# A change to a kernel

A Trainium2 kernel in raw Bass. Each change is traced through the code before it is run; then its result is given, and at the end why.

## The inputs

From the reference program:

~~~python
D_MODEL = 1024
BATCH = 1
SEQ = 256
DEPTH = 2
RET_WIDTH = D_MODEL // 2
RET_HEAD_DIM = 64
RET_HEADS = RET_WIDTH // RET_HEAD_DIM
DIFF_WIDTH = D_MODEL - RET_WIDTH
DIFF_HEAD_DIM = 64
DIFF_V_DIM = 2 * DIFF_HEAD_DIM
DIFF_HEADS = DIFF_WIDTH // DIFF_V_DIM
MIX_WIDTH = RET_WIDTH + DIFF_WIDTH
D_IN_PROJ = 4 * RET_WIDTH + 3 * DIFF_WIDTH
D_FF = -(-8 * D_MODEL // (3 * 256)) * 256
CHUNK = 128
Q_BLOCK = 128
EPS = 1e-6
MIX_WIDTH_2 = D_MODEL
GROUP_WIDTH = MIX_WIDTH_2 // 4
MIX_HEAD_DIM = 64
MIX_HEADS = MIX_WIDTH_2 // MIX_HEAD_DIM
SC_WIDTH = GROUP_WIDTH
SC_KERNEL = 3
MLA_HEADS = 4
MLA_NOPE = 64
MLA_ROPE = 32
MLA_V = GROUP_WIDTH // MLA_HEADS
MLA_Q_RANK = 256
MLA_KV_RANK = 128
ROPE_THETA = 10000.0
CF_WIDTH = GROUP_WIDTH
CF_KERNEL = 31
SWA_Q_HEADS = 4
SWA_KV_HEADS = 2
SWA_HEAD_DIM = GROUP_WIDTH // SWA_Q_HEADS
WINDOW = 128
PEER_HEADS = 8
PEER_NKEYS = 128
PEER_EXPERTS = PEER_NKEYS * PEER_NKEYS
PEER_QDIM = 256
PEER_HALF = PEER_QDIM // 2
PEER_TOPK = 16
def setup_inputs(seed=0):
    out = dict(first_inputs(seed))
    for name, value in second_inputs(seed + 1).items():
        if name != "x":
            out[name + "_2"] = value
    return out
def setup_inputs(seed=0):
    import zlib
    import numpy as np
    out = dict(_drawn_inputs(seed))
    spreads = {}
    factors = {'ret_norm_g': 3.207,
     'dq_norm_g': 3.043,
     'dk_norm_g': 2.896,
     'diff_norm_g': 2.78,
     'mla_q_norm_2': 8.0,
     'mla_kv_norm_2': 7.001,
     'cf_dw_b_2': 4.803,
     'cf_ln_g_2': 7.205,
     'cf_ln_b_2': 6.94,
     'swa_sinks_2': 8.0,
     'mix_norm_g_2': 4.957}
    for name, (base, spread) in spreads.items():
        noise = np.random.default_rng([zlib.crc32(name.encode()), seed]).standard_normal(out[name].shape)
        drawn = base * np.exp(spread * noise) if base else spread * noise
        out[name] = __import__('jax').numpy.asarray(drawn.astype(out[name].dtype))
    for name, factor in factors.items():
        out[name] = (out[name] * factor).astype(out[name].dtype)
    return out
~~~

## The kernel

This version passes the check below. Parts that the changes do not touch are left out, as marked.

~~~python
from contextlib import ExitStack
import numpy as np
import concourse.bass as bass
from concourse import mybir
F32 = mybir.dt.float32
F32R = mybir.dt.float32r
BF16 = mybir.dt.bfloat16
U32 = mybir.dt.uint32
I32 = mybir.dt.int32
ALU = mybir.AluOpType
ACT = mybir.ActivationFunctionType
AX_X = mybir.AxisListType.X
P = 128
DEPTH = 2
SEQ = 256
D = 1024
TT = SEQ // P
DT = D // P
CH = 1024
D_FF = 2816
FF_BLOCKS = D_FF // P
EPS1 = 1e-6
EPS2 = 1e-5
ALPHA = (2 * DEPTH) ** 0.25
NEG = -1e30
REPLACED = -3.0e38
PI = 3.14159250
RH = 8
DH = 4
AH = 4
# ... lines 31 to 35 left out
NK = 128
TOP = 16
QUARTERS = 4
# ... lines 39 to 45 stand in the diff
N2_OUT = N2_PRE + STASH
RUNS = ((0, JQ), (JQ, STASH - JQ), (STASH, 2 * JQ - STASH), (2 * JQ, JQ), (3 * JQ, JQ))
N2 = N2_PRE + 2 * NK
RAW1, PAIR1 = 3, 6
RAW2, PAIR2 = 4, 4
EARLY = 3
AHEAD = 2
ROT = 4
ROW1 = dict(ret_g=64, dq_g=64, dk_g=64, diff_g=128, lq=128, lk=128, dec=16, lam_init=1, out_scale=1)
ROW2 = dict(ln1_g=D, ln1_b=D, ln2_g=D, ln2_b=D, cf_g=256, cf_b=256, sinks=AH)
COL2 = dict(sc_w=2 * SC_K, cf_w=2 * CF_K, cf_bias=2, mq_g=2, mkv_g=1, mix_g=DT)
# ... lines 57 to 77 left out
def plan1():
    p = [(f"xT{i}", "dve", 0) for i in range(4)]
# ... lines 80 to 107 left out
def two_blocks_kernel(nc, x_in, pos_in, stream, col1, row1, col2, row2, small2, sub2, inv_in, out):
    r1, NR1 = spans(ROW1)
# ... lines 110 to 112 left out
    with ExitStack() as ctx:
        def sb(name, shape, dt=F32):
            return ctx.enter_context(nc.sbuf_tensor(name, shape, dt))
        def sem(name):
            return ctx.enter_context(nc.semaphore(name))
        x_res = sb("x_res", [P, TT, D])
# ... lines 119 to 126 left out
        iota_k = sb("iota_k", [P, NK])
        iota_b = sb("iota_b", [P, NK, 2], BF16)
        rel = sb("rel", [P, 3 * P])
        after = sb("after", [P, 3 * P])
        before = sb("before", [P, 3 * P])
        absd = sb("absd", [P, 3 * P])
        causal = sb("causal", [P, 3 * P])
        window = sb("window", [P, AH, 3 * P])
# ... lines 135 to 142 left out
        col1_sb = sb("col1_sb", [P, 2 * DT])
        row2_sb = sb("row2_sb", [P, NR2])
        row1_sb = row2_sb[:, 0:NR1]
# ... lines 146 to 150 left out
        one_i = sb("one_i", [P, 2, GROUP // 2, NK, 2], BF16)
# ... lines 152 to 171 left out
        xn = carve(TT, D)
        rqkT = carve(8, SEQ)
        ret = rqkT[:, 0:4, :].rearrange("p k t -> p (k t)").rearrange("p (t c) -> p t c", t=TT)
        rv = carve(TT, 512)
        rgate = carve(TT, 512)
        dqk = carve(TT, 2, 512)
        dv = carve(TT, 512)
# ... lines 179 to 184 stand in the diff
        sq = prob[:, 0:2].rearrange("p k m c -> p k (m c)")
        attn = carve(4, SEQ)
        mix = xn
        st1 = carve(456)
        ss_x, std_x, rstd_x = st1[:, 0:2], st1[:, 2:4], st1[:, 4:6]
        ss_r, std_r, rstd_r = (st1[:, 256 + 16 * k:272 + 16 * k].rearrange("p (t g) -> p t g", t=TT) for k in range(3))
# ... lines 191 to 207 left out
        mix2 = carve(TT, D)
        hpre = mix2
# ... lines 210 to 263 left out
        stash = [gates[:, 1].rearrange("p t j -> p (t j)").rearrange("p (b t) -> p b t", t=SEQ),
                 w_split[:, PAIR2:2 * RING - PAIR2, :].rearrange("p k c -> p (k c)").bitcast(F32).rearrange(
# ... lines 266 to 285 left out
        ps = ctx.enter_context(nc.psum_tensor("ps", [P, 8, 512], F32))
        acc = [ps[:, i, :] for i in range(4)]
        const_ready = sem("const_ready")
# ... lines 289 to 294 stand in the diff
        arrived = {n: sem(f"{n}_arrived") for n in ("pe", "act", "dve", "pool")}
        w_ready = [sem(f"w_ready{i}") for i in range(max(RAW1, RAW2))]
        first = sem("layer_first")
        entered = {n: sem(f"{n}_entered") for n in ("pe", "act", "dve", "pool")}
        par_ready = sem("par_ready")
        late_ready = sem("late_ready")
        hi_ready = sem("hi_ready")
        lo_ready = sem("lo_ready")
# ... lines 303 to 316 left out
        decay_ready = sem("decay_ready")
        lam_ready = sem("lam_ready")
# ... lines 319 to 324 stand in the diff
        attn_ready = sem("attn_ready")
        hid_full = sem("hid_full")
# ... lines 327 to 340 left out
        banks1, banks2 = plan1(), plan2()
        def bank(banks, name):
            return ps[:, 4 + banks.index[name] % ROT, :]
        def open_bank(pe, banks, name):
            i = banks.index[name]
            if i >= ROT:
                who, n = banks.nth[banks.plan[i - ROT][0]]
                pe.wait_ge(emptied[who], n)
            return bank(banks, name)
        def take_bank(eng, banks, name):
            eng.wait_ge(bank_full, banks.index[name] + 1)
            return bank(banks, name)
        def after_emptied(eng, banks, name):
            who, n = banks.nth[name]
            eng.wait_ge(emptied[who], n)
        class Steps:
            def __init__(self, eng, s):
                self.eng, self.s, self.n = eng, s, 0
            def __call__(self, ins):
                ins.then_inc(self.s, 1)
                self.n += 1
            def settle(self):
                self.eng.wait_ge(self.s, self.n)
        def enter_layer(eng, name, n):
            eng.wait_ge(opened, n)
            eng.sem_inc(entered[name], 1)
        def leave_layer(eng, name, s, n):
            eng.wait_ge(s, n)
            eng.sem_inc(arrived[name], 1)
        block = ctx.enter_context(nc.Block())
        @block.sync
        def _(sp):
            def load(c, slot):
                sp.dma_start(raw[:, slot, :], stream[c]).then_inc(w_ready[slot], 16)
            def load_layer(base, n, slots, params, late):
                for dst, src in params:
                    sp.dma_start(dst, src).then_inc(par_ready, 16)
                head = slots + n % slots
                for c in range(EARLY, head):
                    if c >= slots:
                        sp.wait_ge(lo_ready, c - slots + 1)
                    load(base + c, c % slots)
                    if c == slots - 1:
                        for dst, src in late:
                            sp.dma_start(dst, src).then_inc(late_ready, 16)
                with sp.Fori(0, (n - head) // slots) as i:
                    for k in range(slots):
                        sp.wait_ge(lo_ready, i * slots + (head + k - slots + 1))
                        load(base + i * slots + (head + k), (head + k) % slots)
            def load_early(base):
                for c in range(EARLY):
                    load(base + c, c)
            def turn(n, chunks, following):
                sp.wait_ge(hi_ready, chunks)
                sp.wait_ge(lo_ready, chunks)
# ... lines 396 to 398 left out
                if following is not None:
# ... lines 400 to 406 left out
            sp.dma_start(x_res[:], x_in.rearrange("(t p) d -> p t d", p=P)).then_inc(x_loaded, 16)
# ... lines 408 to 413 left out
            with sp.Fori(0, DEPTH) as l:
                load_layer(l * N1, N1, RAW1, ((col1_sb[:], col1[l]), (row1_sb, row1[l].partition_broadcast(P))), ())
                turn(l + 1, N1, l * N1 + N1)
            def layer2(l, following):
                load_layer(l * N2 + DEPTH * N1, N2, RAW2, ((col2_sb[:], col2[l]), (row2_sb[:], row2[l].partition_broadcast(P))),
                           ((small_sb, small2[l]), (sub_sb, sub2[l])))
                turn(l + (1 + DEPTH), N2, following)
            with sp.Fori(0, DEPTH - 1) as l:
                layer2(l, l * N2 + (DEPTH * N1 + N2))
            layer2(DEPTH - 1, None)
            sp.dma_start(out.rearrange("(t p) d -> p t d", p=P), x_res[:]).then_inc(out_done, 16)
            sp.wait_ge(out_done, 16)
# ... lines 426 to 459 stand in the diff
                        pool.wait_ge(w_used, c - pairs + 1)
# ... lines 461 to 484 stand in the diff
                    self.c += 1
                    return w_hi[slot], w_lo[slot]
                def mm(self, o, lhsT, rhs, start, stop, signal=None):
                    ins = nc.tensor.matmul(o, lhsT, rhs, start=start, stop=stop)
                    if signal is not None:
                        ins.then_inc(signal, 1)
                    elif self.owed:
                        ins.then_inc(w_used, self.owed)
                        self.owed = 0
# ... lines 494 to 497 left out
                    return self.mm(o, a[1], b[0], False, stop, signal)
            def part(pair, *at):
# ... lines 500 to 506 stand in the diff
                        pe.wait_ge(rows_ready, rows + t + 1)
                    for i in range(4):
                        for k in range(2):
                            f = 2 * i + k
                            ins = nc.tensor.transpose(bs[i][:, k * SEQ + t * P:k * SEQ + (t + 1) * P],
# ... lines 512 to 528 stand in the diff
                            end = d == DT - 1
                            w.mm3(outs[t], part(hT, ALL, d, slice(t * P, (t + 1) * P)), part(ww, ALL, k), d == 0, end,
                                  signal if end else None)
                    w.owed += 1
            def hidden_blocks(w, n, ups, unroll, done, begin, finish, beside=None):
                per = ups + 1
                base = w.c
                def chunk(at, i):
                    pe.wait_ge(lo_ready, i * (unroll * per) + (base + at + 1))
                    slot = (base + at) % w.slots
                    return w_hi[slot], w_lo[slot]
                def way_in(at, i, parity, owed):
                    o = ps[:, 4 + parity, :]
                    for k in range(ups):
                        ww = [x.rearrange("p (d c) -> p d c", d=DT) for x in chunk(at + k, i)]
# ... lines 544 to 549 stand in the diff
                    ww = chunk(at, i)
                    pe.wait_ge(hidw_ready, i * unroll + (done + u + 1))
                    w.owed += owed
                    for t in range(TT):
                        for c in range(2):
                            end = t == TT - 1 and c == 1
                            w.mm3(acc[2 * t + c], (hidw_hi[:, parity, t * P:(t + 1) * P], hidw_lo[:, parity, t * P:(t + 1) * P]),
                                  part(ww, ALL, slice(c * 512, (c + 1) * 512)), start, stop,
                                  None if not end else out_full if stop else w_used)
                def one_pass(i, is_first=False, is_last=False):
                    for u in range(unroll):
# ... lines 561 to 564 left out
                        if beside is not None:
# ... lines 566 to 568 left out
                if ups:
                    owed, w.owed = w.owed, 0
                    way_in(0, 0, 0, owed)
                one_pass(0, is_first=True)
                with pe.Fori(1, n // unroll - 1) as i:
                    one_pass(i)
                one_pass(n // unroll - 1, is_last=True)
                w.c += n * per
# ... lines 577 to 583 stand in the diff
                        feature_block(w, b[:, k * SEQ:(k + 1) * SEQ], bank_full if k else None)
                for g in ("dq", "dk", "rv", "dv", "rg"):
                    token_group(w, [open_bank(pe, B, f"{g}{t}") for t in range(TT)], bank_full)
                def ret_scores(h):
                    b = open_bank(pe, B, f"S{h}")
                    r = slice(64 * (h % 2), 64 * (h % 2) + 64)
# ... lines 590 to 592 left out
                def ret_out(h):
                    after_emptied(pe, B, f"S{h}")
                    for t in range(TT):
                        for s in range(TT):
                            end = h == RH - 1 and t == TT - 1 and s == TT - 1
                            w.mm(acc[t][:, h * 64:(h + 1) * 64], scm[:, h % 2, s, t * P:(t + 1) * P],
                                 rv[:, s, h * 64:(h + 1) * 64], s == 0, s == TT - 1, out_full if end else None)
                after_emptied(pe, B, "qk3")
                ret_scores(0)
                after_emptied(pe, B, "rv1")
                for h in range(RH):
                    if h + 1 < RH:
# ... lines 605 to 607 left out
                for h in range(DH):
# ... lines 609 to 614 left out
                for k in range(2 * DH):
                    h, m = k // 2, k % 2
                    b = open_bank(pe, B, f"sc{k}")
                    after_emptied(pe, B, f"dT{h}")
                    r = slice(64 * m, 64 * m + 64)
# ... lines 620 to 622 left out
                def diff_out(h):
                    after_emptied(pe, B, f"aT{h}")
                    for t in range(TT):
                        for s in range(TT):
                            end = h == DH - 1 and t == TT - 1 and s == TT - 1
                            w.mm(acc[2 + t][:, h * P:(h + 1) * P], attnT[:, h % 2, s, t * P:(t + 1) * P],
                                 dv[:, s, h * P:(h + 1) * P], s == 0, s == TT - 1, out_full if end else None)
                for h in range(DH):
# ... lines 631 to 634 left out
                            ins = nc.tensor.transpose(b[:, s * SEQ + t * P:s * SEQ + (t + 1) * P],
                                                      attn[:, (TT * h + t) % 4, s * P:(s + 1) * P], ident[:])
                    ins.then_inc(bank_full, 1)
# ... lines 638 to 652 stand in the diff
                    for k in range(n):
                        feature_block(w, b[:, k * SEQ:(k + 1) * SEQ], bank_full if k == n - 1 else None)
                token_group(w, [open_bank(pe, B, f"m{t}") for t in range(TT)], bank_full)
                b = open_bank(pe, B, "kr")
                ww = [x[:, 0:DT * 32].rearrange("p (d c) -> p d c", d=DT) for x in w.take()]
                for t in range(TT):
                    for d in range(DT):
                        end = t == TT - 1 and d == DT - 1
                        w.mm3(b[:, t * 32:(t + 1) * 32], part(hT, ALL, d, slice(t * P, (t + 1) * P)), part(ww, ALL, d),
                              d == 0, d == DT - 1, bank_full if end else None)
                w.owed += 1
                after_emptied(pe, B, "swk")
                for h in range(AH):
                    b = open_bank(pe, B, f"ws{h}")
                    r = slice(64 * (h // 2), 64 * (h // 2) + 64)
# ... lines 668 to 682 left out
                uq = small_sb[:, slice(*m2["uq"])].rearrange("p (k c) -> p k c", k=2)
                after_emptied(pe, B, "cqT")
# ... lines 685 to 714 left out
                for name, src in (("scT", scy), ("cvT", cv)):
                    b = open_bank(pe, B, name)
                    for t in range(TT):
                        for k in range(2):
                            ins = nc.tensor.transpose(b[:, t * SEQ + k * P:t * SEQ + (k + 1) * P],
                                                      src[:, k, t * P:(t + 1) * P], ident[:])
                    ins.then_inc(bank_full, 1)
                pe.wait_ge(rope_ready, 1)
                for h in range(AH):
                    b = open_bank(pe, B, f"kT{h}")
                    for k, src in ((0, qtok), (1, kcat)):
                        for t in range(TT):
                            ins = nc.tensor.transpose(b[0:QK, k * SEQ + t * P:k * SEQ + (t + 1) * P],
                                                      src[:, t, h, :], ident[:])
                    ins.then_inc(bank_full, 1)
                for h in range(AH):
                    b = open_bank(pe, B, f"ms{h}")
                    after_emptied(pe, B, f"kT{h}")
                    for t in range(TT):
# ... lines 734 to 743 stand in the diff
                        feature_block(w, b[:, k * SEQ:(k + 1) * SEQ], bank_full if k else None)
                def key_scores(h):
                    b = open_bank(pe, B, f"rs{h}")
                    after_emptied(pe, B, f"q{h}")
                    for t in range(TT):
                        for k in range(2):
                            at = (2 * t + k) * NK
                            w.mm(b[:, at:at + NK], pqT[:, h % 2, k, t * P:(t + 1) * P], sub_sb[:, 2 * h + k, :],
# ... lines 752 to 768 left out
                def stash_in(b, i, free):
                    if free:
                        pe.wait_ge(hid_ready, i * 4 + (b - 1))
                    pe.wait_ge(lo_ready, i * 4 + (N2_PRE + b + 1))
                    slot = (N2_PRE + b) % w.slots
                    ww = [x.rearrange("p (d c) -> p d c", d=DT) for x in (w_hi[slot], w_lo[slot])]
                    for d in range(DT):
                        w.mm3(ps[:, 4 + b % 2, 0:SEQ], part(ww, ALL, d), part(hT, ALL, d), d == 0, d == DT - 1,
                              hid_full if d == DT - 1 else None)
                    w.owed += 1
                after_emptied(pe, B, "rs7")
# ... lines 780 to 806 left out
            pe.wait_ge(const_ready, CONSTS)
# ... lines 808 to 813 left out
        def _(act):
# ... lines 815 to 818 left out
            class Split:
                def __init__(self, raws, pairs, head):
                    self.raws, self.pairs, self.head, self.c = raws, pairs, head, 0
                def one(self, c, i=0, step=0):
                    slot = c % self.raws
                    act.wait_ge(w_ready[slot], i * (16 * step // self.raws) + 16 * (c // self.raws + 1))
                    if c >= self.pairs:
                        act.wait_ge(w_used, i * step + (c - self.pairs + 1))
                    A(w_hi[c % self.pairs], raw[:, slot, :], ACT.Copy).then_inc(hi_ready, 1)
# ... lines 828 to 867 left out
            def block1():
                B = banks1
                base = N1 - 3 * FF_BLOCKS
# ... lines 871 to 873 left out
                act.wait_ge(par_ready, 32)
                empty_transposed(B, w, "xT", col1_sb[:, 0:DT])
                A(dece, row1_sb[:, slice(*r1["dec"])], ACT.Exp).then_inc(dec_ready, 1)
# ... lines 877 to 894 left out
                for t in range(TT):
                    nc.scalar.copy(ret[:, t, :], acc[t]).then_inc(ret_copied, 1)
# ... lines 897 to 918 left out
            def block2():
# ... lines 920 to 942 left out
                act.wait_ge(par_ready, 32)
# ... lines 944 to 954 left out
                nc.scalar.copy(mix2[:, :, 0:256], b.rearrange("p (t c) -> p t c", t=TT)).then_inc(emptied["act"], 1)
# ... lines 956 to 966 left out
                A(mix2[:, :, 512:768], cvt, ACT.Silu).then_inc(cfmix_ready, 1)
# ... lines 968 to 1017 left out
                for first, n in RUNS:
# ... lines 1019 to 1025 left out
                    more = first < NK - JQ
                    if first == JQ:
                        act.wait_ge(hidw_ready, first)
                    if first < STASH:
                        def pass_on(i, ahead):
                            for u in range(4):
                                if u < ahead:
                                    w.one(N2_OUT + AHEAD + first + u, i, 4)
                                gates_before(i, u)
                        pass_on(0, 4)
                        with act.Fori(1, n // 4 - 1) as i:
# ... lines 1037 to 1045 left out
            act.wait_ge(const_ready, CONSTS)
            for n, layer, s, m in ((1, block1, hid_ready, FF_BLOCKS), (1 + DEPTH, block2, std_ready, 7)):
                with act.Fori(0, DEPTH) as l:
                    enter_layer(act, "act", l + n)
                    layer()
                    leave_layer(act, "act", s, m)
        @block.vector
        def _(dve):
# ... lines 1054 to 1060 stand in the diff
                step(V.tensor_tensor(absd[:], after[:], before[:], ALU.add))
                step.settle()
            def angles(step):
# ... lines 1064 to 1071 left out
                for t in range(TT):
                    step(V.tensor_scalar(angle, invf, pos_f[:, t:t + 1], None, ALU.mult))
                    step.settle()
                    for b in range(2):
                        r, n = turns[:, b, t, :], turn_n[:, b, t, :]
                        step(V.tensor_scalar(n, angle, float(1 / two_pi), 0.25 * b, ALU.mult, ALU.add))
                        step.settle()
                        step(V.tensor_scalar(n, n, big, None, ALU.add))
                        step.settle()
                        step(V.tensor_scalar(n, n, -big, None, ALU.add))
                        step.settle()
                        for k, c in enumerate(parts):
                            step(V.scalar_tensor_tensor(out=r, in0=n, scalar=-c, in1=angle if k == 0 else r,
                                                        op0=ALU.mult, op1=ALU.add))
                            step.settle()
                        step(V.tensor_scalar(r, r, float(np.pi / 2) * b, PI, ALU.add, ALU.min))
# ... lines 1088 to 1110 left out
            def gated(i, unroll, u, done, base, ups, value, gate, free):
                s = u % 2
                dve.wait_ge(hid_ready, i * unroll + (done + u + 1))
                if free:
                    first = isinstance(i, int) and i == 0 and u < 2
                    dve.wait_ge(w_used, base + u - 1 if first else i * (unroll * (ups + 1)) + (base + (ups + 1) * (u - 1) + ups))
# ... lines 1117 to 1125 left out
            def over(x, n):
                return x.unsqueeze(2).broadcast_to([P, x.shape[1], n])
            def under(x, g):
                return x.unsqueeze(1).broadcast_to([P, g, x.shape[1]])
            def grouped(x, g):
                return x.rearrange("p (g c) -> p g c", g=g)
# ... lines 1132 to 1143 left out
            def block1():
# ... lines 1145 to 1147 left out
                par = lambda k: row1_sb[:, slice(*r1[k])]
                norm_x(step, 1)
                dve.wait_ge(par_ready, 32)
# ... lines 1151 to 1204 left out
                def biased(k):
# ... lines 1206 to 1209 left out
                    for t in range(TT):
                        ins = V.scalar_tensor_tensor(out=prob[:, k % 4, t, :], in0=absd[:, slice_of(t)],
                                                     scalar=-(2.0 ** (-2.0 * (h + 1))), in1=b[:, t * SEQ:(t + 1) * SEQ],
                                                     op0=ALU.mult, op1=ALU.add)
                    ins.then_inc(emptied["dve"], 1)
                    after_emptied(dve, B, f"sc{k}")
                    step(V.tensor_reduce(rowmax[:, k, :], prob[:, k % 4], AX_X, ALU.max))
                    step.settle()
                    V.tensor_scalar(negmax[:, k, :], rowmax[:, k, :], -1.0, None, ALU.mult).then_inc(negmax_ready, 1)
                def difference(h):
                    dve.wait_ge(exp_ready, 2 * h + 2)
                    one, two = 2 * h, 2 * h + 1
                    step(V.reciprocal(rsum[:, one:two + 1, :], sums[:, one:two + 1, :]))
# ... lines 1223 to 1227 left out
                    slots = [(TT * h + t) % 4 for t in range(TT)]
                    for t in range(TT):
                        step(V.tensor_scalar(attn[:, slots[t], :], prob[:, two % 4, t, :], rsum[:, two, t:t + 1], None,
                                             ALU.mult))
                    step.settle()
                    for t in range(TT):
                        V.scalar_tensor_tensor(out=attn[:, slots[t], :], in0=prob[:, one % 4, t, :],
                                               scalar=rsum[:, one, t:t + 1], in1=attn[:, slots[t], :],
                                               op0=ALU.mult, op1=ALU.subtract).then_inc(attn_ready, 1)
                for h in range(DH):
                    biased(2 * h)
                    biased(2 * h + 1)
# ... lines 1240 to 1265 stand in the diff
                step.settle()
                for t in range(TT):
                    step(V.tensor_tensor(sq[:, t, :], mix[:, t, 512:D], mix[:, t, 512:D], ALU.mult))
                step.settle()
                for t in range(TT):
                    step(V.tensor_reduce(ss_d[:, t, :], grouped(sq[:, t, :], DH), AX_X, ALU.add))
                root_of(step, 4)
                step(V.reciprocal(rstd_d, std_d))
                step.settle()
                for t in range(TT):
                    x = grouped(mix[:, t, 512:D], DH)
                    step(V.tensor_tensor(x, x, over(rstd_d[:, t, :], P), ALU.mult))
                step.settle()
                for t in range(TT):
                    x = grouped(mix[:, t, 512:D], DH)
                    V.tensor_tensor(x, x, under(gd, DH), ALU.mult).then_inc(rows_ready, 1)
                empty_transposed(B, "mT", None)
                for c in range(2):
                    dve.wait_ge(out_full, 2 + TT * (c + 1))
                    for t in range(TT):
                        x = x_res[:, t, c * 512:(c + 1) * 512]
                        step(V.tensor_tensor(x, x, acc[2 * t + c], ALU.add))
                step.settle()
                norm_x(step, 5)
                empty_transposed(B, "fT", col1_sb[:, DT:2 * DT])
                base = N1 - 3 * FF_BLOCKS
                up = lambda u: ps[:, 4 + u, SEQ:2 * SEQ]
                for u in range(2):
                    gated(0, 2, u, 0, base, 2, hid[:, u, :], up(u), False)
                with dve.Fori(1, FF_BLOCKS // 2) as i:
                    for u in range(2):
                        gated(i, 2, u, 0, base, 2, hid[:, u, :], up(u), True)
                dve.wait_ge(out_full, LAST_SUMS)
                for t in range(TT):
                    for c in range(2):
                        x = x_res[:, t, c * 512:(c + 1) * 512]
                        step(V.tensor_tensor(x, x, acc[2 * t + c], ALU.add))
                return step.n
            def layer_norm(step, n, full, dst, g, b, stats, mean_var, std, rstd, signal):
                for c in range(2):
                    dve.wait_ge(out_full, full[c])
                    x = slice(c * 512, (c + 1) * 512)
                    for t in range(TT):
                        step(V.scalar_tensor_tensor(out=dst[:, t, x], in0=x_res[:, t, x], scalar=ALPHA, in1=acc[2 * t + c],
                                                    op0=ALU.mult, op1=ALU.add))
# ... lines 1311 to 1317 left out
                step(V.reciprocal(rstd, std))
                step.settle()
                for t in range(TT):
# ... lines 1321 to 1323 left out
                    ins = V.scalar_tensor_tensor(out=x_res[:, t, :], in0=dst[:, t, :], scalar=rstd[:, t:t + 1], in1=b,
                                                 op0=ALU.mult, op1=ALU.add)
                    if signal is not None:
# ... lines 1327 to 1329 left out
            def block2():
                B = banks2
                step = Steps(dve, dve_step)
                empty_transposed = Transposed()
                par = lambda k: row2_sb[:, slice(*r2[k])]
                col = lambda k: col2_sb[:, slice(*c2[k])]
# ... lines 1336 to 1341 stand in the diff
                step(V.tensor_tensor(cfu[:, :, CF_K - 1:], cfa, cfg, ALU.mult))
                after_emptied(dve, B, "scc")
# ... lines 1344 to 1346 left out
                after_emptied(dve, B, "sch")
                def conv(dst, src, taps, w, bias, some):
                    step.settle()
                    for k in some:
                        for c in range(2):
                            x, tap = src[:, c, k:k + SEQ], w[:, c * taps + k:c * taps + k + 1]
                            if k == 0:
                                step(V.tensor_scalar(dst[:, c, :], x, tap, 0.0 if bias is None else bias[:, c:c + 1],
                                                     ALU.mult, ALU.add))
                            else:
                                step(V.scalar_tensor_tensor(out=dst[:, c, :], in0=x, scalar=tap, in1=dst[:, c, :],
                                                            op0=ALU.mult, op1=ALU.add))
                        step.settle()
                conv(scy, scu, SC_K, col("sc_w"), None, range(SC_K))
                after_emptied(dve, B, "scb")
                V.tensor_tensor(scy, scy, scb, ALU.mult).then_inc(conv_ready, 1)
                conv(cv, cfu, CF_K, col("cf_w"), col("cf_bias"), range(CF_SPLIT))
                after_emptied(dve, B, "m1")
                parts = ((0, 256), (256, 384))
                for t in range(TT):
                    for k, (a, z) in enumerate(parts):
                        x = mtok[:, t, a:z]
                        step(V.tensor_tensor_reduce(out=sq2[:, t * 512 + a:t * 512 + z], in0=x, in1=x, scale=1.0 / (z - a),
                                                    scalar=0.0, op0=ALU.mult, op1=ALU.add,
                                                    accum_out=ss_m[:, 2 * t + k:2 * t + k + 1]))
                root_of(step, 1)
                step(V.reciprocal(rstd_m, std_m))
# ... lines 1374 to 1487 left out
                for t in range(TT):
                    x = grouped(mix2[:, t, 256:512], 4)
                    V.tensor_tensor(x, x, over(rstd_x2[:, t, groups[2]], 64), ALU.mult).then_inc(rows_ready, 1)
# ... lines 1491 to 1558 left out
                def onehots(n, i, step, free):
# ... lines 1560 to 1564 left out
                    pairs = lambda x: x.rearrange("p (c k) -> p c k", k=2)
# ... lines 1566 to 1605 left out
            dve.wait_ge(const_ready, CONSTS)
# ... lines 1607 to 1702 left out
~~~

## The check

Each version is built for the chip and then run in the instruction-level simulator with its race detector on. The run must end, and the outputs must be finite and agree with the reference within bounds. A version can fail by a data race, a semaphore race, a deadlock, NaN or inf, wrong values, a read of memory that it has not written, or a refusal by the build. The simulator fills memory that was never written with NaN and refuses most reads of bytes that still belong to an earlier tile.

## Change 1, to the kernel above

~~~diff
--- before.py
+++ after.py
@@ -39,7 +39,8 @@
 JQ = NK // QUARTERS
 GROUP = SEQ // JQ
 PIECES = 3
-N1 = 8 + 5 * 4 + 8 + 3 * FF_BLOCKS
+N1_MIX = 8 + 5 * 4
+N1 = N1_MIX + 8 + 3 * FF_BLOCKS
 N2_MIX = 13 + 4 + 1
 N2_PRE = N2_MIX + 8 + 16
 STASH = 48
@@ -179,6 +180,7 @@
         decay_flat = carve(RH * 3 * P)
         decay = decay_flat.rearrange("p (h c) -> p h c", h=RH)
         dqkT = decay_flat[:, 0:DH * 2 * SEQ].rearrange("p (h k t) -> p h k t", h=DH, k=2)
+        ret_sq = decay_flat[:, DH * 2 * SEQ:DH * 2 * SEQ + TT * 512].rearrange("p (t c) -> p t c", t=TT)
         scm = carve(2, TT, SEQ)
         attnT = scm
         prob = carve(4, 2, SEQ)
@@ -289,6 +291,7 @@
         x_loaded = sem("x_loaded")
         setup_in = sem("setup_in")
         rel_ready = sem("rel_ready")
+        mask_ready = sem("mask_ready")
         dist_step = sem("dist_step")
         opened = sem("opened")
         out_done = sem("out_done")
@@ -319,6 +322,10 @@
         lame_ready = sem("lame_ready")
         out_full = sem("out_full")
         ret_copied = sem("ret_copied")
+        pool_step = sem("pool_step")
+        retsq_ready = sem("retsq_ready")
+        rstd_ready = sem("rstd_ready")
+        retmix_ready = sem("retmix_ready")
         dqk_ready = sem("dqk_ready")
         negmax_ready = sem("negmax_ready")
         exp_ready = sem("exp_ready")
@@ -426,34 +433,34 @@
         @block.gpsimd
         def _(pool):
             pool.memset(ident[:], 0.0).then_inc(const_ready, 1)
-            pool.iota(iota_k[:], pattern=[[1, NK]], base=0, channel_multiplier=0,
-                      allow_small_or_imprecise_dtypes=True).then_inc(rel_ready, 1)
             pool.iota(rel[:], pattern=[[1, 3 * P]], base=-P, channel_multiplier=-1,
                       allow_small_or_imprecise_dtypes=True).then_inc(rel_ready, 1)
             pool.wait_ge(const_ready, 1)
             pool.affine_select(out=ident[:], in_=ident[:], compare_op=ALU.not_equal, fill=1.0, base=0,
                                pattern=[[-1, P]], channel_multiplier=1).then_inc(const_ready, 1)
-            pool.memset(causal[:], 0.0).then_inc(const_ready, 1)
-            pool.wait_ge(const_ready, 3)
-            pool.affine_select(out=causal[:], in_=causal[:], compare_op=ALU.is_ge, fill=NEG, base=P,
-                               pattern=[[-1, 3 * P]], channel_multiplier=1).then_inc(const_ready, 1)
-            pool.wait_ge(rel_ready, 2)
-            for h in range(AH):
-                pool.tensor_scalar(window[:, h], rel[:], 2.0 ** (-2.0 * (h + 1)), 0.0, ALU.mult,
-                                   ALU.add).then_inc(const_ready, 1)
-            pool.wait_ge(const_ready, 4 + AH)
-            for h in range(AH):
-                pool.affine_select(out=window[:, h], in_=window[:, h], compare_op=ALU.is_ge, fill=NEG, base=P,
-                                   pattern=[[-1, 3 * P]], channel_multiplier=1).then_inc(const_ready, 1)
-            pool.wait_ge(const_ready, 4 + 2 * AH)
-            for h in range(AH):
-                pool.affine_select(out=window[:, h], in_=window[:, h], compare_op=ALU.is_gt, fill=NEG, base=0,
-                                   pattern=[[1, 3 * P]], channel_multiplier=-1).then_inc(const_ready, 1)
-            pool.iota(iota_b[:], pattern=[[1, NK], [0, 2]], base=0, channel_multiplier=0,
-                      allow_small_or_imprecise_dtypes=True).then_inc(const_ready, 1)
             pool.memset(eps1[:], EPS1).then_inc(const_ready, 1)
             pool.memset(eps2[:], EPS2).then_inc(const_ready, 1)
-            def split_layer(n, raws, pairs):
+            def second_constants():
+                pool.iota(iota_k[:], pattern=[[1, NK]], base=0, channel_multiplier=0,
+                          allow_small_or_imprecise_dtypes=True).then_inc(mask_ready, 1)
+                pool.iota(iota_b[:], pattern=[[1, NK], [0, 2]], base=0, channel_multiplier=0,
+                          allow_small_or_imprecise_dtypes=True).then_inc(mask_ready, 1)
+                pool.memset(causal[:], 0.0).then_inc(mask_ready, 1)
+                pool.wait_ge(rel_ready, 1)
+                for h in range(AH):
+                    pool.tensor_scalar(window[:, h], rel[:], 2.0 ** (-2.0 * (h + 1)), 0.0, ALU.mult,
+                                       ALU.add).then_inc(mask_ready, 1)
+                pool.wait_ge(mask_ready, 3 + AH)
+                pool.affine_select(out=causal[:], in_=causal[:], compare_op=ALU.is_ge, fill=NEG, base=P,
+                                   pattern=[[-1, 3 * P]], channel_multiplier=1).then_inc(mask_ready, 1)
+                for h in range(AH):
+                    pool.affine_select(out=window[:, h], in_=window[:, h], compare_op=ALU.is_ge, fill=NEG, base=P,
+                                       pattern=[[-1, 3 * P]], channel_multiplier=1).then_inc(mask_ready, 1)
+                pool.wait_ge(mask_ready, 4 + 2 * AH)
+                for h in range(AH):
+                    pool.affine_select(out=window[:, h], in_=window[:, h], compare_op=ALU.is_gt, fill=NEG, base=0,
+                                       pattern=[[1, 3 * P]], channel_multiplier=-1).then_inc(mask_ready, 1)
+            def split_layer(n, raws, pairs, pause, between):
                 def one(c, at):
                     pool.wait_ge(hi_ready, c + 1)
                     if at >= pairs:
@@ -461,24 +468,59 @@
                     pool.tensor_tensor(w_lo[at % pairs], raw[:, at % raws, :], w_hi[at % pairs].bitcast(F32),
                                        ALU.subtract).then_inc(lo_ready, 1)
                 turn = max(raws, pairs)
-                head = turn + n % turn
+                head = max(turn, pause)
+                head += (n - head) % turn
                 for c in range(head):
+                    if between is not None and c == pause:
+                        between()
                     one(c, c)
+                if between is not None and pause == head:
+                    between()
                 with pool.Fori(0, (n - head) // turn) as i:
                     for k in range(turn):
                         one(i * turn + (head + k), head + k)
-            for n, sizes in ((1, (N1, RAW1, PAIR1)), (1 + DEPTH, (N2, RAW2, PAIR2))):
-                with pool.Fori(0, DEPTH) as l:
-                    enter_layer(pool, "pool", l + n)
-                    split_layer(*sizes)
-                    leave_layer(pool, "pool", lo_ready, sizes[0])
-        CONSTS = 4 + 3 * AH + 3
+            def retention_norm():
+                step = Steps(pool, pool_step)
+                T = pool.tensor_tensor
+                after_emptied(pool, banks1, "rg1")
+                pool.wait_ge(par_ready, 32)
+                g = row1_sb[:, slice(*r1["ret_g"])].unsqueeze(1).broadcast_to([P, RH, 64])
+                for t in range(TT):
+                    x = rgate[:, t, :].rearrange("p (h c) -> p h c", h=RH)
+                    step(T(x, x, g, ALU.mult))
+                pool.wait_ge(ret_copied, TT)
+                for t in range(TT):
+                    T(ret_sq[:, t, :], ret[:, t, :], ret[:, t, :], ALU.mult).then_inc(retsq_ready, 1)
+                pool.wait_ge(rstd_ready, 1)
+                for t in range(TT):
+                    x = ret[:, t, :].rearrange("p (h c) -> p h c", h=RH)
+                    step(T(x, x, rstd_r[:, t, :].unsqueeze(2).broadcast_to([P, RH, 64]), ALU.mult))
+                step.settle()
+                for t in range(TT):
+                    T(mix[:, t, 0:512], ret[:, t, :], rgate[:, t, :], ALU.mult).then_inc(retmix_ready, 1)
+            with pool.Fori(0, DEPTH) as l:
+                enter_layer(pool, "pool", l + 1)
+                split_layer(N1, RAW1, PAIR1, N1_MIX + AHEAD, retention_norm)
+                leave_layer(pool, "pool", lo_ready, N1)
+            second_constants()
+            with pool.Fori(0, DEPTH) as l:
+                enter_layer(pool, "pool", l + (1 + DEPTH))
+                split_layer(N2, RAW2, PAIR2, 0, None)
+                leave_layer(pool, "pool", lo_ready, N2)
+        CONSTS = 4
+        MASKS = 4 + 3 * AH
         LAST_SUMS = 2 + 2 * TT + 1
         @block.tensor
         def _(pe):
             class Stream:
                 def __init__(self, slots):
-                    self.slots, self.c, self.owed = slots, 0, 0
+                    self.slots, self.c, self.owed, self.fresh = slots, 0, 0, None
+                def rows(self, d):
+                    if self.fresh is not None and d % 2 == 0:
+                        banks, name = self.fresh
+                        after_emptied(pe, banks, f"{name}{d // 2}")
+                        if d == DT - 2:
+                            self.fresh = None
                 def take(self):
                     pe.wait_ge(lo_ready, self.c + 1)
                     slot = self.c % self.slots
@@ -500,7 +542,7 @@
                 return tuple(x[at] for x in pair)
             hT = (hT_hi, hT_lo)
             ALL = slice(None)
-            def transpose_rows(banks, name, src, rows):
+            def transpose_rows(w, banks, name, src, rows):
                 bs = [open_bank(pe, banks, f"{name}{i}") for i in range(4)]
                 for t in range(TT):
                     if rows is not None:
@@ -512,17 +554,18 @@
                                                       src[:, t, f * P:(f + 1) * P], ident[:])
                         if t == TT - 1:
                             ins.then_inc(bank_full, 1)
-                for i in range(4):
-                    after_emptied(pe, banks, f"{name}{i}")
+                w.fresh = (banks, name)
             def feature_block(w, o, signal):
                 ww = [x.rearrange("p (d c) -> p d c", d=DT) for x in w.take()]
                 for d in range(DT):
                     end = d == DT - 1
+                    w.rows(d)
                     w.mm3(o, part(ww, ALL, d), part(hT, ALL, d), d == 0, end, signal if end else None)
                 w.owed += 1
             def token_group(w, outs, signal):
                 for c in range(DT // 2):
                     ww = [x.rearrange("p (d c) -> p d c", d=2) for x in w.take()]
+                    w.rows(2 * c)
                     for t in range(TT):
                         for k in range(2):
                             d = 2 * c + k
@@ -544,6 +587,7 @@
                         w.owed += owed
                         owed = 0
                         for d in range(DT):
+                            w.rows(d)
                             w.mm3(o[:, k * SEQ:(k + 1) * SEQ], part(ww, ALL, d), part(hT, ALL, d), d == 0, d == DT - 1,
                                   None if d < DT - 1 else hid_full if k == ups - 1 else w_used)
                 def way_out(at, i, parity, u, owed, start, stop):
@@ -577,7 +621,7 @@
             def block1():
                 B = banks1
                 w = Stream(PAIR1)
-                transpose_rows(B, "xT", xn, 0)
+                transpose_rows(w, B, "xT", xn, 0)
                 for i in range(4):
                     b = open_bank(pe, B, f"qk{i}")
                     for k in range(2):
@@ -638,15 +682,17 @@
                     if h >= 1:
                         diff_out(h - 1)
                 diff_out(DH - 1)
-                transpose_rows(B, "mT", mix, TT)
+                pe.wait_ge(retmix_ready, TT)
+                transpose_rows(w, B, "mT", mix, TT)
                 for c in range(2):
                     token_group(w, [acc[2 * t + c] for t in range(TT)], out_full)
-                transpose_rows(B, "fT", xn, 2 * TT)
+                transpose_rows(w, B, "fT", xn, 2 * TT)
+                after_emptied(pe, B, "fT3")
                 hidden_blocks(w, FF_BLOCKS, 2, 2, 0, True, True)
             def block2():
                 B = banks2
                 w = Stream(PAIR2)
-                transpose_rows(B, "xT", x_res, None)
+                transpose_rows(w, B, "xT", x_res, None)
                 for name in ("cfa", "cfg", "scc", "sch", "scb", "swq", "swk"):
                     b = open_bank(pe, B, name)
                     n = 1 if name == "swk" else 2
@@ -734,10 +780,10 @@
                         w.mm(b[:, t * SEQ:(t + 1) * SEQ], qkT[0:QK, h, 0, t * P:(t + 1) * P], qkT[0:QK, h, 1, :],
                              True, True, bank_full if t else None)
                 attend(AH, "pT", lambda s, h: vtok[:, s, h, :], acc[0:2])
-                transpose_rows(B, "mT", mix2, 0)
+                transpose_rows(w, B, "mT", mix2, 0)
                 for c in range(2):
                     token_group(w, [acc[2 * t + c] for t in range(TT)], out_full)
-                transpose_rows(B, "hT", x_res, TT)
+                transpose_rows(w, B, "hT", x_res, TT)
                 def queries(h):
                     b = open_bank(pe, B, f"q{h}")
                     for k in range(2):
@@ -1054,7 +1100,7 @@
             V = nc.vector
             def setup():
                 step = Steps(dve, dist_step)
-                dve.wait_ge(rel_ready, 2)
+                dve.wait_ge(rel_ready, 1)
                 step(V.tensor_scalar(after[:], rel[:], 0.0, None, ALU.max))
                 step(V.tensor_scalar(before[:], rel[:], -1.0, 0.0, ALU.mult, ALU.max))
                 step.settle()
@@ -1240,26 +1286,11 @@
                     if h >= 1:
                         difference(h - 1)
                 difference(DH - 1)
-                dve.wait_ge(ret_copied, TT)
-                for t in range(TT):
-                    step(V.tensor_tensor(sq[:, t, :], ret[:, t, :], ret[:, t, :], ALU.mult))
-                step.settle()
-                for t in range(TT):
-                    step(V.tensor_reduce(ss_r[:, t, :], grouped(sq[:, t, :], RH), AX_X, ALU.add))
+                dve.wait_ge(retsq_ready, TT)
+                for t in range(TT):
+                    step(V.tensor_reduce(ss_r[:, t, :], grouped(ret_sq[:, t, :], RH), AX_X, ALU.add))
                 root_of(step, 3)
-                step(V.reciprocal(rstd_r, std_r))
-                step.settle()
-                after_emptied(dve, B, "rg1")
-                for t in range(TT):
-                    x = grouped(ret[:, t, :], RH)
-                    step(V.tensor_tensor(x, x, over(rstd_r[:, t, :], 64), ALU.mult))
-                step.settle()
-                for t in range(TT):
-                    x = grouped(ret[:, t, :], RH)
-                    step(V.tensor_tensor(x, x, under(par("ret_g"), RH), ALU.mult))
-                step.settle()
-                for t in range(TT):
-                    step(V.tensor_tensor(mix[:, t, 0:512], ret[:, t, :], rgate[:, t, :], ALU.mult))
+                V.reciprocal(rstd_r, std_r).then_inc(rstd_ready, 1)
                 dve.wait_ge(out_full, 2)
                 for t in range(TT):
                     step(V.tensor_copy(mix[:, t, 512:D], acc[2 + t]))
@@ -1336,6 +1367,7 @@
                 step(V.memset(cfu[:, :, 0:CF_K - 1], 0.0))
                 step(V.memset(scu[:, :, 0:SC_K - 1], 0.0))
                 empty_transposed(B, "xT", None)
+                dve.wait_ge(mask_ready, MASKS)
                 dve.wait_ge(par_ready, 32)
                 step(V.tensor_scalar(nsink, par("sinks"), -1.0, None, ALU.mult))
                 after_emptied(dve, B, "cfg")
~~~

### Trace

1. Hunks in order.
- `N1_MIX = 28` names the front of `N1`, which is still 28+8+66 = 102.
- `ret_sq` is a new view on the tail of `decay_flat`.
- New semaphores: `mask_ready` before `first`; `pool_step`, `retsq_ready`, `rstd_ready`, `retmix_ready` after it.
- Pool: set-up is cut to `ident`, `rel`, `eps1`, `eps2`; the masks move to `second_constants`; `split_layer` gains a pause; `retention_norm` is new; `CONSTS` becomes 4 and `MASKS` 16.
- PE: the waits at the end of `transpose_rows` become lazy through `w.fresh` and `w.rows`. PE also waits on `retmix_ready`.
- DVE: `rel_ready` 1, the retention norm reduced to reduce, root and reciprocal, and a `mask_ready` wait in `block2`.

2. Constants. `const_ready` goes memset `ident` 1, select 2, `eps1` 3, `eps2` 4, which equals `CONSTS`. The wait for 1 precedes the other three increments, so only the memset can meet it. `rel_ready` has one increment, and both its waits ask 1.

3. Masks. Two iotas and the `causal` memset give 3, and four `tensor_scalar` give 7 = `3 + AH`. After that wait, the `causal` select gives 8 and four window selects 12 = `4 + 2 * AH`. After that wait, the last four give 16 = `MASKS`. Each in-place select follows a wait that covers its producer, as the Trainium skill's GPSIMD page requires between Pool instructions that may cross cores. `mask_ready` is made before `layer_first`, with the other one-time semaphores. DVE waits for 16 before the `nsink` line; before it stand only memsets of `cfu` and `scu` and the emptying of `xT`. Whether ACT reads a mask directly is left out. The printed `block1` lines read `absd` and not `causal` or `window`.

4. Does `ret_sq` fit? `decay_flat` is 8·384 = 3072 elements; `dqkT` takes 4·2·256 = 2048, and `ret_sq` is 2·512 = 1024, so it ends exactly at 3072. That tail held decay for heads 5 to 7. Could Pool overwrite it early? Pool waits `pool.wait_ge(ret_copied, TT)`; ACT copies the finished `acc`, whose last matmul is in `ret_out(7)` behind `after_emptied(pe, B, f"S{h}")` for S7. The last decay product therefore precedes the squares. `dqkT` writes stay in 0:2048. The next layer's decay comes after the layer turn, and DVE has read `ret_sq` by then.

5. `retention_norm`, one layer. `rg1` emptied and `par_ready` 32 cover `rgate` and `ret_g`. The two `rgate` products take `pool_step` to 2. The squares take `retsq_ready` to 2, DVE reduces, and `V.reciprocal(rstd_r, std_r).then_inc(rstd_ready, 1)` releases Pool. Is the in-place write of `ret` safe against the squares that read it? `rstd_ready` follows DVE's wait for both `retsq_ready` increments, so yes. Two scalings take `pool_step` to 4, and `step.settle()` waits for 4, which covers both `rgate` and `ret` before the final products. The arithmetic is ret·rstd·(gate·g), the old product regrouped. All operands are SBUF, so GPSIMD's lack of PSUM access does not bite. Shapes are [P,8,64] on each side of the products with `g` and `rstd_r`.

6. Destination `mix[:, t, 0:512]` is `xn`. Its earlier readers are the `xT` transposes; `rg1` full comes later on PE, whose matmuls complete in order by the skill's TensorE page. DVE writes only 512:D. PE waits `retmix_ready` 2, then `rows_ready` for TT+t+1, before the `mT` transposes; both halves are covered.

7. DVE's removed lines. The old wait on `ret_copied` is carried by `retsq_ready`. The settle after the reciprocal goes, and no later DVE op reads `rstd_r`. The first `sq` write now sits behind `dve.wait_ge(out_full, 2)`, which needs all attention rows and so the end of every `difference`. The settle after the `mix` copies remains.

8. The pause. `pause` = 30, `turn` = 6, head = 30 + (102−30)%6 = 30. The range runs c = 0..29, never hits 30, and `pause == head` calls `between()` once. Then 12 trips of 6 give 72 chunks; the first trip takes c = 30 in slot 0 and raw 0, the last ends at 101. Total 102 increments, matching `leave_layer`. Layer 2: `N2` = 298, head = 4 + 294%4 = 6, as before the change; `between` is None.

9. Can the pause deadlock? PE needs chunks 0..27 for every projection before retention and attention, and 30 are split. Chunk 29 needs `w_used` 24, which the projections deliver. SP's load c needs `lo_ready` ≥ c−2, so raw chunks through 32 can arrive while Pool sits at 30. ACT would stall only if it took chunk 33 before the root for `std_r`, or if it had not delivered `hi_ready` 30 before then. ACT's placement between its projections and the roots is left out; `AHEAD` = 2 matches the pause, and no printed line shows a cycle. In the rest, Pool waits DVE, DVE waits ACT's root and PE's attention, and PE stops at `retmix_ready` only after `diff_out(DH - 1)`, so that chain ends.

10. Lazy `hT` waits. Bank i holds f = 2i and 2i+1, and `rows(d)` at even d waits for `name{d // 2}` before blocks d and d+1 are read. `feature_block` visits 0, 2, 4, 6; `token_group` calls `rows(2 * c)` for the same values. At d = 6 all four are waited on and `fresh` clears, so later blocks are covered. PE reads of block i run beside writes of block i+1, on other bytes. The first output bank is reopened through `open_bank`, which waits for its own emptying; `mT` outputs go to `acc`, banks 0 to 3. Taking `lo_ready` before the row wait adds no cycle: ACT splitting and emptying do not wait on that matmul.

11. `fT` keeps an explicit wait for `fT3`, as `way_in` writes banks 4 and 5 directly. Its first call, outside the Fori, clears `fresh` with redundant waits. In block 2 the queries consume `hT` fully before `stash_in`, which has no row waits.

12. Layer turns. The clear's lines are left out; the four per-layer semaphores stand after `layer_first` among the other per-layer ones. Each last wait on them precedes its engine's arrival: Pool after all of `lo_ready`, PE and DVE after their layer work. No uncleared waiter shows in the printed code.

13. Weighing. No fault was met in the printed lines. The riskiest new access is Pool's `ret_sq` write over live decay, closed by `pool.wait_ge(ret_copied, TT)` through S7's emptying. What remains open is ACT's unseen chunk order against the pause and any unseen mask reader. The forecast is that the version should pass; a deadlock would be the next candidate.

Verdict before the run: it passes the check (chance of passing: 83 in 100).

### Result

The version passed the check.

## Why change 1 passed

A near version deadlocked:

~~~text
DeadlockException: Deadlock detected!
simulate(): machine quiescent with 13 timeline(s) still parked — deadlock:
  The program has branches, so an instruction said to be still to come may never run.
  Core 0: DVE is stuck at I-9363 (TensorReduce, kernel.py:1288): retsq_ready (Sem146) is 0 and must be >= 2. Nothing found on this core adds to it.
  Core 0: PE is stuck at I-1245 (EventSemaphore, just before kernel.py:551): retmix_ready (Sem148) is 0 and must be >= 2. Nothing found on this core adds to it.
  Core 0: SP is stuck at I-11949 (FusedRegOps, just before kernel.py:381): lo_ready (Sem124) is 30 and must be >= 31. PL I-332 (TensorTensor, kernel.py:468) adds 1
~~~

From that version to this one:

~~~diff
--- before.py
+++ after.py
@@ -475,4 +475,6 @@
                         between()
                     one(c, c)
+                if between is not None and pause == head:
+                    between()
                 with pool.Fori(0, (n - head) // turn) as i:
                     for k in range(turn):
@@ -686,4 +688,5 @@
                     token_group(w, [acc[2 * t + c] for t in range(TT)], out_full)
                 transpose_rows(w, B, "fT", xn, 2 * TT)
+                after_emptied(pe, B, "fT3")
                 hidden_blocks(w, FF_BLOCKS, 2, 2, 0, True, True)
             def block2():
~~~

`split_layer` emits `retention_norm` only where a printed line calls `between()`. For layer 1, `pause` is 28 + 2 = 30 and `turn` is 6, so `head = max(turn, pause)` gives 30 and `(102 - 30) % 6` adds 0. `range(head)` ends at 29, so `c == pause` is never true. The line `if between is not None and pause == head:` makes the one call, between chunk 29 and the `Fori`.

The near version lacks that line, so the whole norm is missing from its program. The message agrees: `retsq_ready` and `retmix_ready` are 0, and for both "Nothing found on this core adds to it". DVE stops at its first `TensorReduce` over `ret_sq`, and PE at the wait before the `mT` transposes. SP's wait for `lo_ready` 31 belongs to load 33; Pool has stopped after chunks 0 to 29. Pool's own wait is not printed; it is likely `hi_ready` 31, with ACT held behind a root that needs DVE's sums.

With the norm emitted, the printed waits close its accesses: `ret_copied` before `ret_sq` is written, `rstd_ready` before `ret` is rewritten, `step.settle()` before the product, and `retmix_ready` before PE reads `mix`. The rule comes from the code: a call keyed to a loop index must meet that index, or be made after the loop.

On a chip. No chip run of this version is shown, and a pass in the simulator leaves that open.

The trace in hindsight. The forecast was right. Step 8 decided it: it ran the range to 29 and found that `pause == head` makes the only call, which is the near version's missing line. Steps 4 to 6 closed the new Pool accesses, and step 9's bound, loads through 32 with Pool at 30, fits SP's wait for 31. The pass settles, for the simulator, step 9's doubt about ACT's chunk order, step 3's about an unseen mask reader, and the unseen clears of step 12. Step 10's remark on ACT also rested on left-out lines. The effect of the explicit `fT3` wait alone was not run.

To carry over. When work is inserted into an unrolled head at a given index, compute the head's length for the real sizes and check that the index is reached; where it equals the length, look for a call after the loop.
